# A change to a kernel

A Trainium2 kernel in raw Bass. Each change is traced through the code before it is run; then its result is given, and at the end why.

## The inputs

From the reference program:

~~~python
D_MODEL = 1024
BATCH = 1
SEQ = 1024
DEPTH = 2
DEC_BATCH = 8
DEC_SEQ = 8
PAST_LEN = 1024
PAGE_SIZE = 128
HEAD_DIM = 64
BLK = 128
DILATED = ((128, 1), (512, 4), (2048, 16))
N_DIL = len(DILATED)
H_A = D_MODEL // (2 * HEAD_DIM)
D_A = H_A * HEAD_DIM
QKV_A = N_DIL * 3 * D_A
D_B = D_MODEL // 2
GROUP_CH = 16
G_B = D_B // GROUP_CH
N_STATE = 64
H_C = D_MODEL // HEAD_DIM
KV_C = H_C // 4
WIN_C = 128
D_FF = 4 * D_MODEL
D_PLE = 256
N_AB = (DEPTH + 1) // 2
N_C = DEPTH // 2
RMS_EPS = 1e-6
NEG_INF = -1e30
kernel_name = 'hybrid_dilated_s5_sinkswa_decoder_step'
~~~

The reference program's inputs, by name, type and shape:

~~~text
x_prompt: float32 [1, 1024, 1024]
x_sample: float32 [8, 8, 1024]
cache_a1_kv: float32 [1, 8, 2, 128, 8, 64]
cache_a2_kv: float32 [1, 8, 2, 512, 8, 64]
cache_a3_kv: float32 [1, 8, 2, 1024, 8, 64]
state_b_re: float32 [1, 8, 32, 64]
state_b_im: float32 [1, 8, 32, 64]
cache_c_kv: float32 [1, 8, 2, 128, 4, 64]
p_prompt: float32 [2, 1, 1024, 256]
p_sample: float32 [2, 8, 8, 256]
w_in_ab: float32 [1, 1024, 5120]
w_out_ab: float32 [1, 1024, 1024]
ssm_a_re: float32 [1, 32, 64]
ssm_a_im: float32 [1, 32, 64]
ssm_log_dt: float32 [1, 32]
ssm_b_re: float32 [1, 32, 64, 16]
ssm_b_im: float32 [1, 32, 64, 16]
ssm_c_re: float32 [1, 32, 16, 64]
ssm_c_im: float32 [1, 32, 16, 64]
ssm_d: float32 [1, 512]
w_glu: float32 [1, 512, 512]
b_glu: float32 [1, 512]
w_in_c: float32 [1, 1024, 1536]
sinks_c: float32 [1, 16]
w_out_c: float32 [1, 1024, 1024]
g_pre_mix: float32 [2, 1024]
g_post_mix: float32 [2, 1024]
g_pre_ffn: float32 [2, 1024]
g_post_ffn: float32 [2, 1024]
g_ple: float32 [2, 1024]
w_ff1: float32 [2, 1024, 4096]
w_ff2: float32 [2, 4096, 1024]
w_ple: float32 [2, 256, 1024]
w_ple_gate: float32 [2, 1024, 1024]
~~~

## The kernel

This version passes the check below. Parts that the changes do not touch are left out, as marked.

~~~python
from contextlib import ExitStack, contextmanager
import concourse.bass as bass
from concourse import mybir
from concourse.alu_op_type import AluOpType as ALU
F32 = mybir.dt.float32
F32R = mybir.dt.float32r
ACT = mybir.ActivationFunctionType
AX = mybir.AxisListType.X
P = 128
D_MODEL = 1024
KC = D_MODEL // P
HEAD_DIM = 64
N_STATE = 64
H_A = 8
H_C = 16
NB, NS = 8, 8
SAMPLE = NB * NS
# ... lines 18 to 23 left out
SEEN = (128, 512, 512)
# ... lines 25 to 35 left out
W_U, W_QKV, W_GLU, W_OUT = 0, 2, 20, (21, 69)
W_FF, W_PLE, W_GATE = (25, 73), (57, 105), (59, 107)
W_QC, W_KC, W_VC, N_SLOTS = 63, 67, 68, 111
# ... lines 39 to 42 left out
UNITS = ([4] * 2 + ([4] * 2 + [2] * 4) * 3 + [4] + [2] * 4 + [2] + [2, 8] * 15 + [8] + [0, 8] + [2] * 4
         + [2] * 5 + [4] + [2] * 4 + [2] + [2, 8] * 15 + [8] + [0, 8] + [2] * 4)
assert len(UNITS) == N_SLOTS
UNITS_AT = [sum(UNITS[:s]) for s in range(N_SLOTS + 1)]
# ... lines 47 to 50 left out
def buffer_of(slot):
    return (slot - sum(w <= slot for w in W_PLE)) % 2
class Count:
    def __init__(self, sem):
        self.sem, self.base, self.extra = sem, 0, 0
    @property
    def at(self):
        return self.base + self.extra
    def add(self, n=1):
        self.extra += n
        return self.at
@contextmanager
def turns(eng, n, per):
    start = {c: c.at for c in per}
    with eng.Fori(0, n) as i:
        for c, k in per.items():
            c.base, c.extra = start[c] + i * k, 0
        yield i
    for c, k in per.items():
        assert c.extra == k, (c.sem, c.extra, k)
        c.base, c.extra = start[c] + n * k, 0
def build(nc, a):
# ... lines 73 to 84 left out
    with ExitStack() as ctx:
# ... lines 86 to 96 left out
        def sem(name):
            return ctx.enter_context(nc.semaphore(name))
# ... lines 99 to 145 left out
             ("sm_sb", SK, F32)],
            [("hv", 2 * ST * S5_COLS, F32), ("ut", 32 * (N_BLK + NB), F32), ("rx", 4 * 1024, F32), ("ys", 512, F32),
             ("ubs", L_BLK * 512, F32)],
            [("e5", 12 * T, F32), ("zb", 4 * T, F32)])
        kt_sb = (kt_sb0, kt_sb1)
        psum = ctx.enter_context(nc.psum_tensor("psum", [P, 8, 512], F32))
        raw_in, hi_made, split, slot_done = sem("raw_in"), sem("hi_made"), sem("split"), sem("slot_done")
        full, free = sem("full"), (sem("free0"), sem("free1"))
        const_in = sem("const_in")
        x_half, x_in, x_out, x_made = sem("x_half"), sem("x_in"), sem("x_out"), sem("x_made")
        sq_made, sq_used, sums_read, inv_made = sem("sq_made"), sem("sq_used"), sem("sums_read"), sem("inv_made")
        tail_mm, tail_sq, tail_out, sig_made, kc_used, rst_mm = (
            sem(n) for n in ("tail_mm", "tail_sq", "tail_out", "sig_made", "kc_used", "rst_mm"))
# ... lines 159 to 164 stand in the diff
        ss_max, vec_arg = sem("ss_max"), sem("vec_arg")
        out_done, kept, v_out, v_turned = sem("out_done"), sem("kept"), sem("v_out"), sem("v_turned")
        sx_in, kv_used, mask_in = sem("sx_in"), sem("kv_used"), sem("mask_in")
        k_in, v_in = (sem("k_in0"), sem("k_in1")), (sem("v_in0"), sem("v_in1"))
        qb_made, ss_mm, ss_masked, ss_exp, ss_norm = (sem(n) for n in ("qb_made", "ss_mm", "ss_masked", "ss_exp", "ss_norm"))
        st_mm, st_taken, spv_mm, spv_taken = (sem(n) for n in ("st_mm", "st_taken", "spv_mm", "spv_taken"))
        ssm_in, vec_act, u_out, ca_made, bt_made, bt_mm, b_evict, k_mm, k_evict, k_made, t_made, ca_parked, b_parked, k_parked, t_parked = (
            sem(n) for n in ("ssm_in", "vec_act", "u_out", "ca_made", "bt_made", "bt_mm", "b_evict", "k_mm", "k_evict",
                             "k_made", "t_made", "ca_parked", "b_parked", "k_parked", "t_parked"))
        kz_in, ub_in, bm_in, ubs_in, t_in, h0_in, d_in, ca_in, ys_out, ys_in = (
            sem(n) for n in ("kz_in", "ub_in", "bm_in", "ubs_in", "t_in", "h0_in", "d_in", "ca_in", "ys_out", "ys_in"))
        ut_mm, ut_act, ut_dve, v_mm, v_taken, ys_mm, ys_taken, hp_made, y_mm, y_taken, turn_mm, state_out = (
            sem(n) for n in ("ut_mm", "ut_act", "ut_dve", "v_mm", "v_taken", "ys_mm", "ys_taken", "hp_made", "y_mm",
                             "y_taken", "turn_mm", "state_out"))
        w_dif, w_exp, comb_made, so_made, mix_back, mix_high, mix_low = (
            sem(n) for n in ("w_dif", "w_exp", "comb_made", "so_made", "mix_back", "mix_high", "mix_low"))
        mix_out = (sem("mix_out0"), sem("mix_out1"))
        og_loaded = (sem("og_loaded0"), sem("og_loaded1"))
        def tiles(t, n):
            return t[:, :].rearrange("p (n c) -> p n c", n=n)
        XA, XD, TMP = tiles(xa, KC), tiles(xd, KC), tiles(tmp, 2)
# ... lines 186 to 204 left out
        QST, QCST = tiles(q_st, 8), tiles(qc_st, 16)
# ... lines 206 to 208 left out
        def prompt_cols(g, i):
            if g == 0:
                return lambda x: x[:, :, bass.ds(SAMPLE + i * P, P)]
            if g == 1:
                return lambda x: x[:, :, bass.ds(SAMPLE + i[1] * 512 + i[0], P, 4)]
            return lambda x: x[:, :, bass.ds(SAMPLE + i, P, 8)]
        def key_cols(g, i, nk):
            if nk == 1:
                return prompt_cols(g, i)
# ... lines 218 to 222 left out
        def over_tiles(eng, g, per_tile, tile):
            if g == 1:
                def pair(i, first, last):
                    tile((i, 0), 1, None if first else ((i - 1, 1), 2), ((i, 1), 2))
# ... lines 227 to 231 left out
            else:
# ... lines 233 to 236 left out
                first = 2 - g // 2
                with turns(eng, 7 - first, per_tile) as i:
                    tile(i + first, nk, (i + (first - 1), nk), (i + (first + 1), nk))
                tile(7, nk, (6, nk), None)
        class Units:
            def __init__(self):
                self.full, self.done, self.free = Count(full), Count(slot_done), (Count(free[0]), Count(free[1]))
            def wait(self, eng, last):
                c = self.done if last else self.full
                eng.wait_ge(c.sem, c.add())
# ... lines 247 to 255 left out
            def per(self, *slots):
# ... lines 257 to 262 left out
        N_A_STEPS, N_C_STEPS = 3 * 8 * 4, 8 * 8
        @block.sync
        def _(sp):
            spl, stored, units = Count(split), Count(out_done), Units()
            made, oout, keeps = Count(o_made), Count(o_out), Count(kept)
            xin, xout, xm = Count(x_in), Count(x_out), Count(x_made)
            fed = [0]
            def feed(slot, first=False):
                if not first:
                    sp.wait_ge(split, spl.add())
                src = a["wall"][bass.ds(slot, 1), :, :].rearrange("a p n -> p (a n)")
                sp.dma_start(w_raw[:, :], src).then_inc(raw_in, 16)
            def feed_to(end):
                n = end - fed[0]
                if not fed[0]:
                    feed(0, first=True)
# ... lines 279 to 289 left out
            sp.dma_start(XA[:, 0:4, :], a["xT"][:, 0:4, :]).then_inc(x_half, 16)
            sp.dma_start(XA[:, 4:8, :], a["xT"][:, 4:8, :]).then_inc(x_in, 16)
# ... lines 292 to 323 left out
            for g in range(3):
                first = W_QKV + 6 * g
# ... lines 326 to 360 left out
                sp.dma_start(qk_keep[:, g, :, :], XA[:, :, 0:SAMPLE]).then_inc(kept, 16)
                keeps.add(32)
                feed_to(first + 9)
                def tile(i, nk, before, after, g=g):
                    sp.wait_ge(o_made, made.add())
# ... lines 366 to 390 left out
            sp.wait_ge(pv_mm, N_A_STEPS)
# ... lines 392 to 456 left out
            for layer in range(2):
# ... lines 458 to 468 left out
                sp.dma_start(x_keep, XA).then_inc(x_out, 16)
# ... lines 470 to 495 left out
                if layer == 0:
                    feed_to(W_GATE[0] + 6)
                    sp.wait_ge(x_in, xin.at)
                    for m in range(KC):
                        sp.wait_ge(x_made, xm.add())
                        sp.dma_start(x_keep[:, m, :], XA[:, m, :]).then_inc(x_out, 16)
                        xout.add(16)
                    feed_to(W_VC + 4)
                    sp.wait_ge(slot_done, W_VC + 1)
                    sp.wait_ge(free[0], UNITS_AT[W_VC + 1] // 2)
                    sp.wait_ge(free[1], UNITS_AT[W_VC + 1] // 2)
# ... lines 507 to 510 left out
                    sp.wait_ge(o_made, made.add(8))
# ... lines 512 to 514 left out
                    sp.wait_ge(out_done, stored.at)
                else:
                    feed_to(N_SLOTS)
                    for m in range(KC):
                        sp.wait_ge(x_made, xm.add())
                        store(a["yT"][:, m, :], XA[:, m, :])
            sp.wait_ge(out_done, stored.at)
            sp.wait_ge(x_out, xout.at)
            sp.wait_ge(o_out, oout.at)
            sp.wait_ge(kept, keeps.at)
        @block.gpsimd
        def _(pool):
            def split_slot(slot, high, low):
                pool.wait_ge(raw_in, 16 * (slot + 1))
# ... lines 529 to 535 stand in the diff
                    continue
                if slot >= 2:
                    earlier = slot - 2 - any(slot - 2 <= w < slot for w in W_PLE)
                    pool.wait_ge(slot_done, earlier + 1)
                for layer in range(2):
                    if slot == W_FF[layer] + 1:
                        pool.wait_ge(lo_made, LO_MIXED[layer] + 16)
                    elif slot == W_GATE[layer]:
                        pool.wait_ge(whole_sum, (5, 14)[layer])
                    elif slot == W_GATE[layer] + 1:
                        pool.wait_ge(lo_made, LO_MIXED[layer] + 24 + 2 * FF_BLOCKS + 24)
                split_slot(slot, w_hi[buffer_of(slot)], w_lo[buffer_of(slot)])
        @block.tensor
# ... lines 549 to 556 stand in the diff
            def whole_sums():
                pe.wait_ge(part_added, added.add(8))
                pe.wait_ge(free[0], u.free[0].at)
                for c in range(3):
                    mm = pe.matmul(UNIT[0][:, c, :], mean[:, :], rs[:, c * CH:(c + 1) * CH], start=True, stop=True)
                mm.then_inc(whole_sum, 1)
                pe.wait_ge(sums_read, rms.add())
            def halves(slot, kcs):
                return [t[buffer_of(slot)][:, 0:2048].rearrange("p (k c) -> p k c", k=kcs) for t in (w_hi, w_lo)]
            def slot_ready():
                pe.wait_ge(split, spl.add())
            def mean_square(c, tail):
                cols = slice(c * CH, c * CH + CH)
# ... lines 570 to 580 left out
            def part_of_unit(slot, m, kc, c, XH, XL):
                WH, WL = halves(slot, KC)
# ... lines 583 to 592 left out
            def mixed_tail(slot):
                slot_ready()
                both_units_free()
                for c in range(3):
                    for m in range(2):
                        for kc in range(KC):
                            mm = part_of_unit(slot, m, kc, c, HH, HL)
                        if c == 2:
                            mm.then_inc(slot_done if m else full, 1)
                        elif m:
# ... lines 603 to 605 left out
            def arrive(slot, XH, XL, tail):
                slot_ready()
                both_units_free()
                for c in range(3):
                    pe.wait_ge(sums_read, rms.at + 2 + c)
                    for kc in range(KC):
# ... lines 612 to 615 left out
                        for m in range(2):
                            mm = part_of_unit(slot, m, kc, c, XH, XL)
# ... lines 618 to 622 left out
            def features(slot, XH, XL, kcs=KC, n_units=2, done=1, arriving=False, after={}, kcs_used=False):
                WH, WL = halves(slot, kcs)
                for m in range(n_units):
                    cols = slice(m * P, m * P + P)
                    s = m % 2
                    late(free[s], u.free[s].at)
                    u.free[s].add()
                    for kc in range(kcs):
                        if arriving and m == 0:
                            pe.wait_ge(lo_made, lo.add())
                        for w, x in ((WH, XH), (WL, XH), (WH, XL)):
                            first, last = kc == 0 and w is WH and x is XH, kc == kcs - 1 and x is XL
                            for c in range(3):
                                mm = pe.matmul(UNIT[s][:, c, :], w[:, kc, cols], x[:, kc, c * CH:(c + 1) * CH],
                                               start=first, stop=last)
# ... lines 638 to 647 left out
            def values(slot, XT=HH, XT_LO=HL, arriving=False):
                WH, WL = halves(slot, KC)
                for n, tt in enumerate(((0, 1, 2), (3, 4, 5), (6, 7), (8,))):
# ... lines 651 to 653 left out
                    tokens = [(lambda x: x[:, :, 0:P]) if t == 8 else prompt_cols(0, t) for t in tt]
                    def part_of(c, kc):
                        XH, XL = tokens[c](XT), tokens[c](XT_LO)
# ... lines 657 to 675 left out
            def slot_pairs(n, first, XH, XL, arriving=False):
                if arriving:
                    for k in range(2):
                        slot_ready()
                        features(first + k, XH, XL, arriving=k == 0)
                    n -= 1
                with turns(pe, n, {spl: 2, **u.per(2, 2)}):
                    for k in range(2):
                        slot_ready()
                        features(first + k, XH, XL)
            def attend(g, heads, keys, vals):
                steps, per_kv = heads // 2, 1 if heads == H_A else 4
                staged = QST if heads == H_A else QCST
# ... lines 689 to 695 stand in the diff
                            h = 2 * k + hh
                            kt = h // 2 if per_kv == 1 else h // 8
                            mm = pe.matmul(psum[:, k % 2, hh * 256:hh * 256 + nk * P], staged[:, h, :], K[:, kt],
                                           start=True, stop=True)
                        mm.then_inc(s_mm, 1)
                    def turn(k, nk):
                        pe.wait_ge(exp_made, n_exp.add())
                        m = n_ptt.add()
                        late(pt_taken, m - 2)
                        for hh in range(2):
                            for kb in range(nk):
                                o = (k % 2) * 512 + hh * 256 + kb * P
                                mm = pe.transpose(psum[:, 2 + k % 2, hh * 256 + kb * P:hh * 256 + kb * P + P],
                                                  pr[:, o:o + P], ident[:, :])
                        mm.then_inc(pt_mm, 1)
                    def weigh(k, i, nk):
                        if k == 0:
                            late(o_made, n_o.add() - 1)
                        pe.wait_ge(pt_taken, n_pv.add())
                        for hh in range(2):
                            h = 2 * k + hh
                            c = (h // per_kv) * HEAD_DIM
                            for kb in range(nk):
                                t = value_tile(g, i) - (nk - 1 - kb)
                                o = (k % 2) * 512 + hh * 256 + kb * P
                                mm = pe.matmul(psum[:, 4 + h // 8, (h % 8) * HEAD_DIM:(h % 8 + 1) * HEAD_DIM],
                                               pt[:, o:o + P], vals[:, bass.ds(t, 1), c:c + HEAD_DIM],
                                               start=kb == 0, stop=kb == nk - 1)
                        mm.then_inc(pv_mm, 1)
                    def outputs_turned():
                        pe.wait_ge(o_made, n_o.at)
# ... lines 727 to 732 left out
                    for k in range(steps):
# ... lines 734 to 736 left out
                        elif before:
                            turn(steps - 2 + k, before[1])
                        if k >= 3:
                            if k == 3 and before and heads == H_C:
                                outputs_turned()
                            weigh(k - 3, i, nk)
                        elif before:
                            weigh(steps - 3 + k, *before)
                    if not after:
                        turn(steps - 2, nk)
                        weigh(steps - 3, i, nk)
                        turn(steps - 1, nk)
                        weigh(steps - 2, i, nk)
# ... lines 750 to 758 stand in the diff
            whole_sums()
            for k in range(2):
                slot_ready()
                values(W_U + k, arriving=k == 0)
            for g in range(3):
                for k in range(2):
                    slot_ready()
                    values(W_QKV + 6 * g + k)
                if g == 0:
                    pe.wait_ge(ca_made, 1)
                    pe.wait_ge(bt_made, 1)
                    for r in range(8):
                        if r >= 2:
# ... lines 772 to 777 left out
                    for r in range(4):
                        if r:
                            pe.wait_ge(k_evict, 2 * r)
                        for k in range(4):
                            for c in range(2):
                                for h in range(2):
                                    rows = slice(64 * h, 64 * h + 64)
                                    mm = pe.matmul(psum[0:16, 6 + h, k * P:k * P + P], BB[rows, c, 4 * r + k, :],
                                                   CAE[rows, c, 4 * r + k, 0:8, :], start=c == 0, stop=c == 1)
                        mm.then_inc(k_mm, 1)
                slot_pairs(2, W_QKV + 6 * g + 2, HH, HL)
# ... lines 789 to 791 left out
                attend(g, H_A, XA[:, 4:8, :], V)
            pe.wait_ge(sx_in, 48)
            pe.wait_ge(o_made, n_o.at)
            KSN, VSN = tiles(ks_new, 12), tiles(vs_new, 3)
            QB, PT = qb[:, :].rearrange("p (g b c) -> p g b c", g=3, b=2), tiles(sp_t, 12)
            qbm, kin, vin, ssm_, sse, stt_, spt_ = Count(qb_made), [Count(s) for s in k_in], [Count(s) for s in v_in], Count(ss_masked), Count(ss_norm), Count(st_taken), Count(spv_taken)
            som = Count(so_made)
            def pair_scores():
# ... lines 800 to 802 left out
                late(ss_masked, ssm_.add() - 1)
# ... lines 804 to 807 left out
                for n in range(6):
                    g = n % 3
                    bank, first, width = (0, P + 64 * g, 64) if n < 3 else (g, 0, SEEN[g])
                    for b in range(2):
                        for j in range(4):
                            keys = KSN[:, 4 * g + j, :] if n < 3 else KK[g][b][:, j, :]
                            mm = pe.matmul(psum[32 * j:32 * j + 32, bank, first:first + width], QB[:, g, b, 32 * j:32 * j + 32], keys,
# ... lines 815 to 828 left out
            def pair_outputs():
                pe.wait_ge(spv_taken, spt_.add() - 1)
                for b in range(2):
                    pe.wait_ge(v_in[b], vin[b].add(208))
                    vb = tiles((va, v_sb)[b], 9)
                    for n in range(12):
                        rows = slice(0, 64 if n < 3 else P)
                        for j in range(4):
                            v = VSN[0:64, n, j * P:(j + 1) * P] if n < 3 else vb[:, n - 3, j * P:(j + 1) * P]
                            mm = pe.matmul(psum[32 * j:32 * j + 32, 6, b * P:b * P + P], PT[rows, n, 32 * j:32 * j + 32], v,
# ... lines 839 to 875 left out
            def block_outputs(r, bank, rows_out, cols, states):
                for k in range(4):
# ... lines 878 to 881 left out
                    for c in range(2):
                        for h in range(2):
                            rows = slice(64 * h, 64 * h + 64)
                            mm = pe.matmul(psum[0:rows_out, bank + h, k * P:k * P + P], states(c, j)[rows], CA[rows, c, j, 1:9, :],
# ... lines 886 to 890 left out
            for r in range(4):
# ... lines 892 to 895 left out
                block_outputs(r, 4 + 2 * (r % 2), NB, slice(N_BLK, N_BLK + NB), lambda c, j: H0[:, c, j, :]).then_inc(ys_mm, 1)
            for z in range(2):
# ... lines 898 to 901 left out
                for r in (2 * z, 2 * z + 1):
                    block_outputs(r, 2 * r, P, slice(0, N_BLK), lambda c, j: HV[:, c, j, 0:N_BLK]).then_inc(y_mm, 1)
# ... lines 904 to 930 left out
            for layer in range(2):
                if layer == 1:
# ... lines 933 to 940 left out
                    for t in range(9):
                        first = 0 if t == 8 else SAMPLE + t * P
                        mm = pe.transpose(psum[:, 6, 8 * t:8 * t + 8], rs[0:8, first:first + P], ident[0:8, 0:8])
# ... lines 944 to 946 left out
                    features(W_KC, HL, HH)
                    slot_ready()
                    values(W_VC, HL, HH)
                    u.all_free(pe)
                    attend(0, H_C, KCT, VC)
# ... lines 952 to 984 left out
                def ff_up(slot):
                    slot_ready()
                    features(slot, HH, HL)
                    lo.add(2)
                def ff_down(slot, h):
                    slot_ready()
                    pe.wait_ge(lo_made, lo.at - (0 if slot == up + 31 else 2))
                    features(slot, HIDH[h], HIDL[h], kcs=2, n_units=8)
                arrive(up, HH, HL, True)
                lo.add(2)
                with turns(pe, 7, {spl: 4, lo: 4, **u.per(2, 8, 2, 8)}):
# ... lines 996 to 1017 left out
        def _(act):
            u, squ, lo, scl, tails, rd = Units(), Count(sq_used), Count(lo_made), Count(scaled), Count(tail_mm), Count(sums_read)
            xm, own = Count(x_made), Count(act_own)
            n_s, n_max, n_ptx, n_pt, n_pv, n_o, n_sc = (Count(s) for s in (s_mm, max_made, pt_mm, pt_mm, pv_mm, o_made, w_dif))
            n_turn, n_out = Count(turned), Count(o_out)
            def late(sem_, value):
                if not (isinstance(value, int) and value <= 0):
                    act.wait_ge(sem_, value)
# ... lines 1026 to 1028 left out
            def inverse_root(dst):
                act.wait_ge(sums_read, rd.at)
                act.activation(dst, dst, ACT.Exp, scale=-0.5).then_inc(inv_made, 1)
# ... lines 1032 to 1038 left out
            def part(kc, half, squares=TMP):
                late(part_added, parts.add() - 2)
                act.activation(squares[:, half, :], XA[:, kc, :], ACT.Square)\
                    .then_inc(part_made, 1)
            parts, wholes, squr = Count(part_added), Count(whole_sum), Count(sq_used)
            def high(dst, src, ready, n):
                act.wait_ge(ready, n)
                act.activation(dst, src, ACT.Copy).then_inc(hi_act, 1)
# ... lines 1047 to 1050 left out
            def take(dst, m, last, func=ACT.Copy, **kw):
                u.wait(act, last)
                act.activation(chunked(dst), UNIT[m % 2], func, **kw).then_inc(free[m % 2], 1)
                u.free[m % 2].add()
            def take_pairs(n, buf, first=0):
                with turns(act, n, u.per(2, 2)) as i:
                    for k in range(4):
                        take(buf[:, bass.ds(i * 4 + k + first, 1), :].rearrange("p a t -> p (a t)"), k, k % 2 == 1)
            def take_values(buf, cols):
                for n, (t, k) in enumerate(((0, 3), (3, 3), (6, 2), (8, 1))):
                    rows = slice(0, SAMPLE) if n == 3 else slice(0, P)
                    u.wait(act, n == 3)
                    s = n % 2
                    act.activation(buf[rows, t:t + k, cols], psum[rows, 3 * s:3 * s + k, 0:256], ACT.Copy).then_inc(free[s], 1)
# ... lines 1065 to 1079 stand in the diff
                            stage(i, k)
                    def exps(k):
                        act.wait_ge(max_made, n_max.add())
                        late(pt_mm, n_ptx.add() - 2)
                        for hh in range(2):
                            h = 2 * k + hh
                            o = (k % 2) * 512 + hh * 256
                            mm = act.activation(pr[:, o:o + nk * P], sm[:, o:o + nk * P], ACT.Exp, bias=stat[:, h:h + 1],
                                                accum_out=stat[:, 16 + h:17 + h])
                        mm.then_inc(exp_made, 1)
                    def turned_out(k, nk):
                        act.wait_ge(pt_mm, n_pt.add())
                        late(pv_mm, n_pv.add() - 2)
                        o = (k % 2) * 512
                        act.activation(pt[:, o:o + 512].rearrange("p (h c) -> p h c", h=2)[:, :, 0:nk * P],
                                       psum[:, 2 + k % 2, :].rearrange("p (h c) -> p h c", h=2)[:, :, 0:nk * P],
                                       ACT.Copy).then_inc(pt_taken, 1)
# ... lines 1097 to 1099 left out
                    for k in range(steps):
# ... lines 1101 to 1103 left out
                        elif before:
                            turned_out(steps - 2 + k, before[1])
                        if k == 4 and before and heads == H_C:
# ... lines 1107 to 1109 left out
                    if heads == H_C:
                        act.wait_ge(w_dif, n_sc.add())
                        act.activation(stat[:, 48:64], stat[:, 32:48], ACT.Exp).then_inc(w_exp, 1)
                    if after:
                        stage(after[0], steps - 1)
                    else:
                        turned_out(steps - 2, nk)
                        turned_out(steps - 1, nk)
                        if heads == H_C:
                            outputs_high(i)
                per = {n_s: steps, n_max: steps, n_ptx: steps, n_pt: steps, n_pv: steps}
                if heads == H_C:
                    per |= {n_sc: 1, n_turn: 1}
                over_tiles(act, g, per, tile)
# ... lines 1124 to 1140 left out
            for k in range(1, 9):
                mm = act.activation(RP[:, :, k], vec(V_X), ACT.Exp, scale=float(k))
            mm.then_inc(vec_act, 1)
            for k in range(2):
                take_values(V, slice(256 * k, 256 * k + 256))
            act.wait_ge(lo_made, lo.at)
            for g in range(3):
# ... lines 1148 to 1152 left out
                for k in range(2):
                    take_values(V, slice(256 * k, 256 * k + 256))
                if g == 0:
                    for r in range(8):
                        act.wait_ge(bt_mm, r + 1)
                        act.activation(bm_e[:, 512 * r:512 * r + 512], psum[:, 6 + r % 2, :], ACT.Copy).then_inc(b_evict, 1)
                    act.wait_ge(b_parked, 16)
                    act.wait_ge(k_parked, 16)
                take_pairs(2, XA)
                u.all_free(act)
                if g == 0:
                    act.wait_ge(zeroed, 1)
                attend(g, H_A)
            smx, stm, kvu = Count(ss_max), Count(st_mm), Count(kv_used)
# ... lines 1167 to 1170 left out
            def pair_probs_turned():
                act.wait_ge(st_mm, stm.add())
                act.wait_ge(kv_used, kvu.at)
                act.activation(PT[0:64, 0:3, :], psum[0:64, 3, 0:384].rearrange("p (g c) -> p g c", g=3), ACT.Copy)
                act.activation(PT[:, 3:11, :], psum[:, 4:6, :].rearrange("p b (n c) -> p (b n) c", c=P), ACT.Copy)
                act.activation(PT[:, 11, :], psum[:, 3, 384:512], ACT.Copy).then_inc(st_taken, 1)
            pair_exp()
            for z in range(4):
# ... lines 1179 to 1182 left out
                act.activation(so[:, :], psum[:, 6, 0:256], ACT.Copy).then_inc(so_made, 1)
# ... lines 1184 to 1186 left out
            for r in range(0, 8, 2):
                act.wait_ge(ut_mm, r + 1)
                act.activation(UT[:, 4 * r:4 * r + 4, 0:N_BLK], psum[:, r % 4, :].rearrange("p (g b) -> p g b", g=4), ACT.Copy).then_inc(ut_act, 1)
            act.wait_ge(ut_mm, 9)
            act.activation(UT[:, :, N_BLK:], psum[:, 4, 0:32 * NB].rearrange("p (g b) -> p g b", g=32), ACT.Copy).then_inc(ut_act, 1)
            act.wait_ge(zeroed, 2)
            for i, (j0, n) in enumerate(V_CHUNKS):
                act.wait_ge(v_mm, i + 1)
                for c in range(2):
                    act.activation(HV[:, c, j0:j0 + n, 1:], psum[:, 2 * (i % 4) + c, 0:n * (N_BLK + NB)].rearrange("p (j b) -> p j b", j=n),
                                   ACT.Copy).then_inc(v_taken, 1)
            def groups(t, r, h):
                return t[:, :, r * P:(r + 1) * P].rearrange("p s (k h c) -> p h k s c", k=4, h=2)[:, h]
            for r in range(4):
                act.wait_ge(ys_mm, r + 1)
                for h in range(2):
                    act.activation(groups(UBS, r, h)[0:NB], psum[0:NB, 4 + 2 * (r % 2) + h, :].rearrange("p (k s c) -> p k s c", k=4, s=NS),
                                   ACT.Copy).then_inc(ys_taken, 1)
            for z in range(2):
                for r in (2 * z, 2 * z + 1):
                    act.wait_ge(y_mm, r + 1)
                    for h in range(2):
                        act.activation(groups(YT, r, h), psum[:, 2 * r + h, :].rearrange("p (k s c) -> p k s c", k=4, s=L_BLK),
                                       ACT.Copy).then_inc(y_taken, 1)
# ... lines 1211 to 1220 left out
            act.wait_ge(zeroed, 3)
# ... lines 1222 to 1227 left out
            for m in range(4):
# ... lines 1229 to 1233 left out
                for b in range(2):
                    act.wait_ge(turned, n_turn.add())
                    act.activation(HH[:, 0:4, SAMPLE + (2 * m + b) * P:SAMPLE + (2 * m + b + 1) * P],
                                   psum[:, 6 + b, :].rearrange("p (k c) -> p k c", c=P), ACT.Copy).then_inc(mix_high, 1)
            high(HH[:, 7, :], TMP[:, 1, :], scaled, scl.add())
            lo.add(4)
            for layer in range(2):
                if layer == 1:
                    act.wait_ge(rst_mm, 1)
                    act.activation(rst[:, :], psum[:, 6, 0:72].rearrange("p (t k) -> p t k", k=8)[:, :, 0], ACT.Copy).then_inc(act_own, 1)
                    act.wait_ge(act_own, own.add())
                    u.skip(2, 2, 2, 2, 2)
                    for n, tt in enumerate(((0, 1, 2), (3, 4, 5), (6, 7), (8,))):
                        rows = slice(0, SAMPLE) if n == 3 else slice(0, P)
# ... lines 1248 to 1253 left out
                    act.wait_ge(zeroed, 4)
# ... lines 1255 to 1265 left out
                    act.activation(PTC[0:64, 8:16, :], psum[0:64, 6:8, :].rearrange("p b (n c) -> p (b n) c", c=P),
                                   ACT.Copy).then_inc(st_taken, 1)
# ... lines 1268 to 1296 left out
                def high_of(X, kind, i):
                    kc, cols = cut(i)
                    act.wait_ge(x_made, xm.add())
                    act.activation(X[:, kc, cols], XA[:, kc, cols], ACT.Copy, scale=G[:, layer, kind, kc:kc + 1]).then_inc(hi_act, 1)
                def square_of(i):
                    kc, cols = cut(i)
                    late(sq_used, squ.add() - 6)
                    act.activation(SQ[:, i % 6, :], XA[:, kc, cols], ACT.Square).then_inc(sq_made, 1)
# ... lines 1305 to 1369 left out
                for m in range(8):
# ... lines 1371 to 1374 left out
                    if layer == 0:
                        late(part_added, parts.add() - 1)
                        act.activation(sq7, XA[:, m, :], ACT.Square).then_inc(part_made, 1)
                        act.activation(HL[:, m, :], XA[:, m, :], ACT.Copy, scale=G[:, 1, 0, m:m + 1]).then_inc(hi_act, 1)
# ... lines 1379 to 1383 left out
        def _(dve):
# ... lines 1385 to 1388 left out
            n_s, n_exp, n_pv, n_out, n_we, n_turn = (Count(s) for s in (s_mm, exp_made, pv_mm, o_out, w_exp, turned))
# ... lines 1390 to 1392 left out
            def late(sem_, value):
                if not (isinstance(value, int) and value <= 0):
                    dve.wait_ge(sem_, value)
# ... lines 1396 to 1415 left out
            def normalise(layer, kind):
                inverse()
                first = lo.at
                for kc in range(KC + 1):
                    if kc < KC:
                        if kc >= 2:
                            dve.wait_ge(lo_made, first + kc - 1)
# ... lines 1423 to 1431 left out
            def residual(layer, kind, X, high_, low_, tail):
# ... lines 1433 to 1436 left out
                def scale(i):
# ... lines 1438 to 1449 left out
                def add_old(i, scaled_since):
                    c, kc, cols = cut(i)
                    dve.wait_ge(dve_own, own.at - scaled_since)
                    dve.tensor_tensor(XA[:, kc, cols], XA[:, kc, cols], X[:, kc, cols], ALU.add).then_inc(x_made, 1)
# ... lines 1454 to 1470 left out
            def attend(g, heads):
                steps = heads // 2
                def sums_done(last):
# ... lines 1474 to 1477 left out
                    else:
                        dve.wait_ge(exp_made, last)
# ... lines 1480 to 1483 left out
                def outputs():
                    dve.wait_ge(pv_mm, n_pv.add(steps))
# ... lines 1486 to 1492 left out
                    dve.tensor_tensor(dst.rearrange("p (h d) -> p h d", h=heads),
                                      psum[:, 4:4 + heads // 8, :].rearrange("p b (h d) -> p (b h) d", h=8), inv, ALU.mult)\
                        .then_inc(o_made, 1)
# ... lines 1496 to 1498 left out
                def tile(i, nk, before, after):
                    for k in range(steps):
                        dve.wait_ge(s_mm, n_s.add())
# ... lines 1502 to 1505 left out
                        dve.tensor_tensor(out, psum[:, k % 2, :].rearrange("p (h c) -> p h c", h=2)[:, :, 0:nk * P],
                                          m.unsqueeze(1).broadcast_to([P, 2, nk * P]), ALU.add).then_inc(s_masked, 1)
                        if k == 0 and before:
                            sums_done(done)
                        dve.wait_ge(s_masked, n_mk.add())
# ... lines 1511 to 1520 left out
                    if heads == H_C:
                        dve.wait_ge(max_made, n_s.at)
# ... lines 1523 to 1528 left out
                per = {n_s: steps, n_exp: steps, n_mk: steps, n_pv: steps}
# ... lines 1530 to 1678 left out
            dve.memset(QST, 0.0).then_inc(zeroed, 1)
# ... lines 1680 to 1686 left out
            dve.wait_ge(pv_mm, N_A_STEPS)
            step(dve.memset(qb[:, :], 0.0))
            OAS = tiles(oas, 4)
            def pair_queries(z):
                late(ss_mm, ssm_.at)
                for b in range(2):
                    for par in range(2):
                        rows = slice(64 * par, 64 * par + 64)
# ... lines 1695 to 1711 left out
            def pair_taken(z):
                dve.wait_ge(spv_mm, spv.add())
                for par in range(2):
                    rows = slice(64 * par, 64 * par + 64)
# ... lines 1716 to 1760 left out
            dve.memset(HV[:, :, :, 0:1], 0.0).then_inc(zeroed, 1)
# ... lines 1762 to 1800 left out
            dve.memset(ZB[:, :, PADS:T], 0.0).then_inc(zeroed, 1)
# ... lines 1802 to 1806 left out
            for m in range(4):
                dve.wait_ge(free[m % 2], UNITS_AT[W_GLU] // 2 + m // 2 + 1)
# ... lines 1809 to 1817 left out
            for layer in range(2):
                if layer == 1:
# ... lines 1820 to 1822 left out
                    for m in range(8):
                        u.wait(dve, m % 2 == 1)
                        dve.tensor_tensor(chunked(XA[:, m, :]), UNIT[m % 2], chunked(rs[:, :]), ALU.mult).then_inc(free[m % 2], 1)
                        u.free[m % 2].add()
                        if m == 0:
                            dve.memset(qc_st[:, :], 0.0).then_inc(zeroed, 1)
# ... lines 1829 to 1837 left out
                    dve.wait_ge(s_mm, N_A_STEPS + N_C_STEPS)
# ... lines 1839 to 1892 left out
                def ff_down(add_parts=False, between={}):
                    for m in range(8):
# ... lines 1895 to 1897 left out
                        dve.tensor_tensor(chunked(XA[:, m, :]), chunked(XA[:, m, :]), UNIT[m % 2], ALU.add).then_inc(free[m % 2], 1)
# ... lines 1899 to 1925 left out
                for m in range(8):
# ... lines 1927 to 1938 left out
                    dve.tensor_tensor(XA[:, m, :], XA[:, m, :], TMP[:, m % 2, :], ALU.add).then_inc(x_made, 1)
# ... lines 1940 to 1943 left out
def _layouts(i):
# ... lines 1945 to 1959 left out
    def columns(slot, w):
        for c in range(0, w.shape[1], 256):
            slot = put(slot, w[:, c:c + 256])
# ... lines 1963 to 2084 left out
~~~

## The check

Each version is built for the chip and then run in the instruction-level simulator with its race detector on. The run must end, and the outputs must be finite and agree with the reference within bounds. A version can fail by a data race, a semaphore race, a deadlock, NaN or inf, wrong values, a read of memory that it has not written, or a refusal by the build. The simulator fills memory that was never written with NaN and refuses most reads of bytes that still belong to an earlier tile.

## Change 1, to the kernel above

~~~diff
--- before.py
+++ after.py
@@ -159,6 +159,7 @@
         part_made, part_added, whole_sum = sem("part_made"), sem("part_added"), sem("whole_sum")
         scaled, hi_act, lo_made = sem("scaled"), sem("hi_act"), sem("lo_made")
         dve_own, act_own = sem("dve_own"), sem("act_own")
+        q_pool = sem("q_pool")
         q_ready, s_mm, s_masked, max_made, exp_made = (sem(n) for n in ("q_ready", "s_mm", "s_masked", "max_made", "exp_made"))
         pt_mm, pt_taken, pv_mm, o_made, o_out = (sem(n) for n in ("pt_mm", "pt_taken", "pv_mm", "o_made", "o_out"))
         turned, zeroed = sem("turned"), sem("zeroed")
@@ -529,7 +530,32 @@
                 pool.tensor_copy(high[:, :], w_raw[:, :]).then_inc(hi_made, 1)
                 pool.wait_ge(hi_made, slot + 1)
                 pool.tensor_tensor(low[:, :], w_raw[:, :], high[:, :].bitcast(F32), ALU.subtract).then_inc(split, 1)
+            def queries(g, heads, t):
+                steps = heads // 2
+                scored = (8 * g + t - 1) * steps if heads == H_A else N_A_STEPS + (t - 1) * steps
+                i = (t // 2, t % 2) if g == 1 else t
+                for k in range(steps):
+                    if t or g:
+                        pool.wait_ge(s_mm, scored + k + 1)
+                    for par in (range(2) if heads == H_A else ((k // 2) % 2,)):
+                        rows = slice(64 * par, 64 * par + 64)
+                        q = prompt_cols(g, i)(XA[:, k:k + 1, :])[rows]
+                        mm = pool.tensor_scalar((QST if heads == H_A else QCST)[rows, 2 * k + par:2 * k + par + 1, :], q,
+                                                HEAD_DIM ** -0.5, None, ALU.mult)
+                    mm.then_inc(q_pool, 1)
+            def queries_around(slot, first, g, heads, n_zeroed):
+                if slot == first + 1:
+                    pool.wait_ge(zeroed, n_zeroed)
+                    pool.wait_ge(free[0], UNITS_AT[first if heads == H_A else W_KC] // 2)
+                    pool.wait_ge(free[1], UNITS_AT[first if heads == H_A else W_KC] // 2)
+                    queries(g, heads, 0)
+                elif slot == first + 2:
+                    for t in range(1, 8):
+                        queries(g, heads, t)
             for slot in range(N_SLOTS):
+                for g in range(3):
+                    queries_around(slot, W_QKV + 6 * g + 6, g, H_A, 1)
+                queries_around(slot, W_VC + 1, 0, H_C, 4)
                 if slot in W_PLE:
                     pool.wait_ge(lo_made, LO_MIXED[W_PLE.index(slot)] + 24 + 2 * FF_BLOCKS)
                     split_slot(slot, side_hi, side_lo)
@@ -549,8 +575,8 @@
         def _(pe):
             u, spl = Units(), Count(split)
             sqm, rms, lo, added, tsq = Count(sq_made), Count(sums_read), Count(lo_made), Count(part_added), Count(tail_sq)
-            n_q, n_s, n_mask, n_exp, n_ptt, n_pt, n_pv, n_o = (
-                Count(s) for s in (q_ready, s_mm, s_masked, exp_made, pt_taken, pt_mm, pv_mm, o_made))
+            n_q, n_qp, n_s, n_mask, n_exp, n_ptt, n_pt, n_pv, n_o = (
+                Count(s) for s in (q_ready, q_pool, s_mm, s_masked, exp_made, pt_taken, pt_mm, pv_mm, o_made))
             def late(sem_, value):
                 if not (isinstance(value, int) and value <= 0):
                     pe.wait_ge(sem_, value)
@@ -689,7 +715,9 @@
                 def tile(i, nk, before, after):
                     K = key_cols(g, i, nk)(keys)
                     def scores(k):
-                        pe.wait_ge(q_ready, n_q.add())
+                        pe.wait_ge(q_pool, n_qp.add())
+                        if heads == H_C:
+                            pe.wait_ge(q_ready, n_q.add())
                         m = n_mask.add()
                         late(s_masked, m - 2)
                         for hh in range(2):
@@ -750,9 +778,9 @@
                         weigh(steps - 1, i, nk)
                         if heads == H_C:
                             outputs_turned()
-                per = {n_q: steps, n_mask: steps, n_exp: steps, n_ptt: steps, n_pv: steps, n_o: 1}
+                per = {n_qp: steps, n_mask: steps, n_exp: steps, n_ptt: steps, n_pv: steps, n_o: 1}
                 if heads == H_C:
-                    per[lo] = 1
+                    per |= {lo: 1, n_q: steps}
                 over_tiles(pe, g, per, tile)
                 pe.wait_ge(o_made, n_o.at)
             pe.wait_ge(const_in, 64)
@@ -1065,15 +1093,14 @@
                     u.free[s].add()
             def attend(g, heads):
                 steps = heads // 2
-                staged = QST if heads == H_A else QCST
                 def stage(i, k):
-                    late(s_mm, n_s.add() - steps)
-                    for par in range(2):
-                        rows = 64 * (par if heads == H_A else (k // 2) % 2)
+                    n_s.add()
+                    if heads == H_C:
+                        late(s_mm, n_s.at - steps)
+                        par, rows = 1 - (k // 2) % 2, 64 * ((k // 2) % 2)
                         q = prompt_cols(g, i)(XA[:, k:k + 1, :])[64 * par:64 * par + 64]
-                        mm = act.activation(staged[rows:rows + 64, 2 * k + par:2 * k + par + 1, :], q, ACT.Copy,
-                                            scale=HEAD_DIM ** -0.5)
-                    mm.then_inc(q_ready, 1)
+                        act.activation(QCST[rows:rows + 64, 2 * k + par:2 * k + par + 1, :], q, ACT.Copy,
+                                       scale=HEAD_DIM ** -0.5).then_inc(q_ready, 1)
                 def tile(i, nk, before, after):
                     if not before:
                         for k in range(steps):
~~~

### Trace

1. The hunks in order.
- Hunk 1: new semaphore `q_pool`.
- Hunk 2: GpSimd gains `queries` and `queries_around`; writes `QST`/`QCST` from `XA`; waits on `s_mm`, `zeroed`, `free[0]`, `free[1]`; increments `q_pool`; called at the head of each slot trip.
- Hunk 3: PE gains the counter `n_qp`.
- Hunk 4: `scores` waits on `q_pool`, and on `q_ready` only for `H_C`.
- Hunk 5: PE's `per` holds `n_qp`, plus `n_q` for `H_C`.
- Hunk 6: ScalarE's `stage` writes nothing for `H_A`; for `H_C` it writes one head of `QCST` per step.

2. What gets written. For `H_A` the old code wrote rows `64*par`, head `2k+par`, from `XA[:, k]` rows `64*par`. The pool loop writes the same, with the same scale 0.125. For `H_C`, let p = (k//2)%2. The old destination rows were `64*p` for both heads. The pool takes par = p: destination rows `64*p`, head `2k+p`, source rows `64*p`. ScalarE takes par = 1-p: destination rows `64*p`, head `2k+1-p`, source rows `64*(1-p)`. At k=0: pool head 0 from rows 0:64, ScalarE head 1 from rows 64:128. At k=2: pool head 5, ScalarE head 4, both into rows 64:128. Both heads are covered, in disjoint bytes.

3. Operands. All pool operands are SBUF, source and destination start on the same partition (0 or 64), and the scalar is an immediate. The Trainium skill ("GPSIMD Engine Reference") states that each Q7 core serves its own 16 partitions, which these operands respect. `t` is a Python integer, so the column slices are static. For g=1, `i = (t//2, t%2)`: t=0 gives (0,0), t=1 gives (0,1), t=7 gives (3,1) with start SAMPLE+512+3, step 4. PE's `pair` begins `tile((i, 0), 1, ..., ((i, 1), 2))`, the same order.

4. Counts. The pool increments `q_pool` `steps` times per tile: 32 per group, 96 after three groups, then 64 more, 160 in all. PE adds one per `scores`, and `n_qp: steps` matches. For `H_C`, `q_ready` now starts from 0 on both sides, 64 increments and 64 waits. ScalarE still calls `n_s.add()` once per `stage`, so `n_s.at - steps` at the first `H_C` step is 97-8 = 89, as before.

5. Overwriting a staged head. `scored + k + 1` at g=0, t=1, k=0 is 1: the scores of tile 0, step 0, which read heads 0 and 1. At g=1, t=0, k=0 it is 28+1 = 29, tile 7 of group 0, step 0. At g=2, t=7, k=3 it is 88+4 = 92. For `H_C`, t=1, k=0 gives 97, and t=7, k=7 gives 152. Each is the last reader of those heads. The memsets are covered by `zeroed` 1 and 4.

6. Are the queries in `XA` when tile 0 is staged? For g=0, `first` = 8. UNITS_AT[8] = 4+4+4+4+2+2+2+2 = 24, so each `free` must reach 12. ScalarE's `take_values` gives 2 per semaphore per slot (8 after slots 0 to 3), and `take_pairs` gives 4 more, the last being `XA[:, 6]` and `XA[:, 7]`. For `H_C`, UNITS_AT[67] covers slots 63 to 66, the DVE writes of `XA[:, 0:8]`. Both waits close the read.

7. Deadlock around g=0. Tile 0 is staged at the head of slot 9, after slot 8 is split; PE has all of slots 4 to 7. Slot 9's split waits on `slot_done` 8, met before `attend`. SP feeds slot 9 after split 9. Tiles 1 to 7 are staged at the head of slot 10, before its split. Each waits on `s_mm` of the earlier tile, which needs only attention work. SP's wait for slot 10 needs split 10 (slot 9 done), already given, so SP reaches its `tile` stores. For `H_C`, `first` = 69, tiles at slots 70 and 71, `feed_to(W_VC + 4)` = 72 feeds slot 71 after split 71, given by slot 70. No cycle appears in the printed lines.

8. The double write under one increment. For `H_A` the loop `for par in range(2)` issues two instructions and `mm.then_inc(q_pool, 1)` sits on the second. par=0 writes partitions 0:64, head 2k (cores 0 to 3); par=1 writes partitions 64:128, head 2k+1 (cores 4 to 7). Does completion of the second imply the first has landed? The same skill page states that consecutive Pool instructions are no barrier between cores and that each core moves to the next instruction once its own share is done. It also states that an instruction completes only when all eight cores report, idle cores included, and the Trainium skill ("TensorE: Matmul & The Clock Gate") calls GpSimd FIFO per core. So cores 0 to 3 report on the second instruction only after their share of the first. PE's read `staged[:, h, :]` for h=2k follows `pe.wait_ge(q_pool, ...)`, and is ordered by that per-core sequence. This is the thinnest ordering in the change.

9. The removed ScalarE waits. `late(s_mm, ...)` is gone for `H_A`. ScalarE's `exps` waits on `max_made`, which follows DVE's `s_mm` wait, so it stays downstream of PE. `stat` writes for heads 2k, 2k+1 of tile t+1 follow `max_made`; the DVE lines that guard `stat` are left out. PE formerly inherited ScalarE's `u.all_free(act)` through `q_ready`; it now inherits the pool's waits on both `free` at 12, which cover banks 0 to 5 and `XA[:, 4:8]`. Banks 6 and 7 are untouched by `H_A` attention in the printed lines.

10. Can two increments meet one wait? `q_pool` has one producer. `free` at 12 cannot be passed by later units: slot 8's units come only after `attend`. For `H_C`, values above UNITS_AT[67]//2 need PE to reuse each unit after `late(free[s], ...)`, so increments are ordered. `zeroed` 1 is the `QST` memset, the first printed increment.

11. Later writers of `XA` and of overlaid buffers. The pool's last read of `XA` in a group precedes its `q_pool` increment, which precedes PE's last scores, `pv_mm` and later units; the next `take_pairs` waits on `full` from PE. For `H_C` the writes after attention follow PE too. Tile 0 of `H_C` writes `QCST` after `zeroed` 4, so the overlay is as safe as the memset. For g=1, 2 `QST` is written after both `free` waits and `s_mm` 29 or 61.

12. Weighing. Counts, indices and buffer reuse agree, and no cycle shows in printed lines. The riskiest new access is PE's read of head 2k of `QST`, written by the par=0 instruction, closed by `mm.then_inc(q_pool, 1)` with `pe.wait_ge(q_pool, n_qp.add())` under the per-core order of step 8. A reported data race there is the first alternative, a deadlock through SP's unprinted lines the second. The forecast is a pass.

Verdict before the run: it passes the check (chance of passing: 66 in 100).

### Result

The version failed with a data race.

~~~text
RaceCondition: Serialization hazard (Pool instruction with Q7 core 4 reading SBUF partitions 64-79 then Pool instruction with Q7 core 0 reading SBUF partitions 64-79): the earlier instruction is Pool instruction #23 and engine Pool is only synchronized with Pool instructions through #22 when the current instruction issues; two Q7 cores both reading, or both writing, the same 16 SBUF partitions at the same time can corrupt data and hang the Pool engine (seen on trn2 hardware). Make the Pool engine wait for the earlier instruction's completion before it issues the current one.
Earlier instruction:
I-933 :  PL TensorTensor wait:S[hi_made]>=9 out=[dt.float32r@w_lo0_set:[[2184, 128], [1, 2184]]] in=[dt.float32@w_raw_set:[[2184, 128], [1, 2184]], dt.float32@w_hi0_set:[[2184, 128], [1, 2184]]] op=AluOpType.subtract  update:S[split]++1
Current instruction:
I-938 :  PL TensorScalarPtr out=[dt.float32@q_st_set+65664:[[1024, 64], [1, 128]]] in=[dt.float32@xa_set+559168:[[8736, 64], [1, 128]], 0.125] op0=AluOpType.mult reverse0=False op1=AluOpType.bypass reverse1=False apply_transpose=False is_tensor_scalar_addr=False is_scalar_tensor_tensor=False is_tensor_tensor_scan=False negate_second_output=False  update:S[q_pool]++1
~~~

## Trying a fix

The message sets `I-933`, the slot 8 subtract on 128 partitions, against `I-938`, the `par` 1 `tensor_scalar` of `queries(0, H_A, 0)`. Q7 cores are counted from an operand's start partition, so core 4 serves partitions 64-79 in `I-933` and core 0 serves them in `I-938`. Pool's last wait on itself is `hi_made` 9, which covers the copy, #22, and not the subtract, #23. The new call at slot 9 set this off. A repair needs `split` to reach `slot` before either call of `queries`. The reverse slip follows: the next `tensor_copy(high...)` spans 128 partitions after unawaited 64-row queries, so `q_pool` must be awaited too. After tile `t` it stands at `scored + 2 * steps`: 4 for the first tile, 104 for the first `H_C` tile. Between queries, cores 0-3 never exchange partitions.

~~~diff
--- before.py
+++ after.py
@@ -544,6 +544,8 @@
                                                 HEAD_DIM ** -0.5, None, ALU.mult)
                     mm.then_inc(q_pool, 1)
+                pool.wait_ge(q_pool, scored + 2 * steps)
             def queries_around(slot, first, g, heads, n_zeroed):
                 if slot == first + 1:
+                    pool.wait_ge(split, slot)
                     pool.wait_ge(zeroed, n_zeroed)
                     pool.wait_ge(free[0], UNITS_AT[first if heads == H_A else W_KC] // 2)
@@ -551,4 +553,5 @@
                     queries(g, heads, 0)
                 elif slot == first + 2:
+                    pool.wait_ge(split, slot)
                     for t in range(1, 8):
                         queries(g, heads, t)
~~~

Each change between 128-row and 64-row Pool work now waits for completion in both directions. `split` gains one per slot, so `slot` counts every earlier split, and `q_pool` ends at 32, 64, 96 and 160. Both are incremented by Pool alone, before the waits, so neither wait can deadlock or miscount. The remaining risk is a fault hidden behind the first, likely around `XA` or `QCST` in left-out lines. A pass is the likelier outcome. Chance of passing: 82 in 100.

The patched version passed the check.

The run confirms that with the added waits the check reports no race and no deadlock; the patched version was not run on a chip. The patch cures the fault and keeps the change whole. The `q_pool` wait sits inside `queries`, so it also follows tiles 1 to 6 of each group, where only 64-row queries come next and the hazard cannot arise. The try's sentence that `q_pool` must be awaited holds for tile 0 only. After tile 7 the next split, at slot `first + 2`, first waits for `slot_done` to reach `first + 1`, so PE must have finished slot `first`. In the printed order of slots PE takes that slot after `attend`, whose scores wait for every query; for the last groups this order rests partly on left-out lines. By this reading one wait after `queries(g, heads, 0)` would do, together with the two waits on `split`. No run tested any of the three added lines alone.

## Why change 1 failed

The deciding rule comes from the message: two Q7 cores must not both read, or both write, the same 16 partitions at once, even in different tensors. The message reports corruption and hangs on trn2.

In the original kernel `hi_made` and the chain `split`, `feed`, `raw_in` ordered every printed Pool instruction after its predecessor. The queries were placed ahead of the next slot's `raw_in` wait, outside that chain.

The trace in hindsight. Step 3 assumed that "each Q7 core serves its own 16 partitions, which these operands respect", and step 8 built on it with "partitions 64:128, head 2k+1 (cores 4 to 7)". The message puts core 0 on partitions 64-79, so both statements are false.

Step 8 cited the no-barrier warning but applied it only inside `queries`. The order of `queries` against its Pool neighbours in `split_slot` went unchecked. Step 7's "after slot 8 is split" took issue order for completion: `queries_around` has no wait on `split`, and `free` 12 comes from slots 0 to 7. That gap was printed.

The counts of steps 4 to 6 hold. The first alternative of step 12, a race through one `q_pool` increment for two writes, did not appear: that pairing stands unchanged in the patched version.

To carry over. When the operands of two GpSimd instructions start at different partitions, check whether any 16 partitions fall to different Q7 cores in the two, as with a 64-row operand that starts at partition 64 beside a full 128-partition one. If so, and both instructions read, or both write, those partitions, the later instruction must be ordered after the earlier one's completion, by a direct wait, an explicit drain or through another engine's waits, even where the tensors differ. The race detector refuses such an unordered pair when both read, or both write, the same partitions.
